# A change to a kernel

A Trainium2 kernel in raw Bass for eight cores. Each change is traced through the code before it is run; then its result is given, and at the end why.

## The inputs

From the reference program:

~~~python
D_MODEL = 1024
BATCH = 8
SEQ = 2048
DEPTH = 1
DEC_BATCH = 128
DEC_SEQ = 4
GM_WIDTH = D_MODEL
GM_HEADS = 8
GM_HEAD_DIM = GM_WIDTH // GM_HEADS
GM_CHUNK = 128
SSM_WIDTH = D_MODEL
SSM_HEAD_DIM = 64
SSM_HEADS = SSM_WIDTH // SSM_HEAD_DIM
SSM_GROUPS = 2
SSM_STATE = 128
SSM_CHUNK = 128
CONV_WIDTH = 4
CONV_DIM = SSM_WIDTH + 2 * SSM_GROUPS * SSM_STATE
MEM_LEN = 256
MEM_HEADS = 4
MEM_WIDTH = D_MODEL
MEM_HEAD_DIM = MEM_WIDTH // MEM_HEADS
MIX_WIDTH = GM_WIDTH + SSM_WIDTH + MEM_WIDTH
SPLIT_SIZES = (2 * GM_WIDTH, GM_WIDTH, SSM_WIDTH, CONV_DIM, SSM_HEADS, MEM_WIDTH, MEM_WIDTH)
IN_WIDTH = sum(SPLIT_SIZES)
SPLIT_POINTS = tuple(int(v) for v in np.cumsum(SPLIT_SIZES)[:-1])
EPS = 1e-6
def setup_inputs(seed: int = 0) -> dict:
    key = jax.random.key(seed)
    ks = jax.random.split(key, 26)
    f32 = jnp.float32
    def nrm(k, shape, scale):
        return jax.random.normal(k, shape, f32) * scale
    u_dt = jax.random.uniform(ks[14], (DEPTH, SSM_HEADS), f32)
    dt0 = jnp.exp(u_dt * (math.log(0.1) - math.log(0.001)) + math.log(0.001))
    return {
        'x_prompt': nrm(ks[0], (BATCH, SEQ, D_MODEL), 1.0),
        'x_sample': nrm(ks[1], (DEC_BATCH, DEC_SEQ, D_MODEL), 1.0),
        'mem_prompt': nrm(ks[2], (BATCH, MEM_LEN, D_MODEL), 1.0),
        'state_ssm': nrm(ks[3], (DEPTH, DEC_BATCH, SSM_HEADS, SSM_HEAD_DIM, SSM_STATE), 0.1),
        'state_conv': nrm(ks[4], (DEPTH, DEC_BATCH, CONV_WIDTH - 1, CONV_DIM), 1.0),
        'cache_mem_k': nrm(ks[5], (DEPTH, DEC_BATCH, MEM_LEN, MEM_HEADS, MEM_HEAD_DIM), 1.0),
        'cache_mem_v': nrm(ks[6], (DEPTH, DEC_BATCH, MEM_LEN, MEM_HEADS, MEM_HEAD_DIM), 1.0),
        'norm_g': 1.0 + nrm(ks[7], (DEPTH, D_MODEL), 0.02),
        'w_in': nrm(ks[8], (DEPTH, D_MODEL, IN_WIDTH), D_MODEL ** -0.5),
        'gm_norm_g': 1.0 + nrm(ks[9], (DEPTH, GM_WIDTH), 0.02),
        'gm_norm_b': nrm(ks[10], (DEPTH, GM_WIDTH), 0.02),
        'gm_w_spatial': nrm(ks[11], (DEPTH, GM_HEADS, GM_CHUNK, GM_CHUNK), 0.05),
        'gm_b_spatial': 1.0 + nrm(ks[12], (DEPTH, GM_HEADS, GM_CHUNK), 0.02),
        'conv_w': nrm(ks[13], (DEPTH, CONV_WIDTH, CONV_DIM), CONV_WIDTH ** -0.5),
        'conv_b': nrm(ks[15], (DEPTH, CONV_DIM), 0.02),
        'dt_bias': dt0 + jnp.log(-jnp.expm1(-dt0)),
        'a_log': jnp.log(jax.random.uniform(ks[16], (DEPTH, SSM_HEADS), f32, minval=1.0, maxval=16.0)),
        'd_skip': 1.0 + nrm(ks[17], (DEPTH, SSM_HEADS), 0.02),
        'ssm_norm_g': 1.0 + nrm(ks[18], (DEPTH, SSM_WIDTH), 0.02),
        'mem_norm_g': 1.0 + nrm(ks[19], (DEPTH, D_MODEL), 0.02),
        'w_mem_k': nrm(ks[20], (DEPTH, D_MODEL, MEM_WIDTH), D_MODEL ** -0.5),
        'w_mem_v': nrm(ks[21], (DEPTH, D_MODEL, MEM_WIDTH), D_MODEL ** -0.5),
        'w_out': nrm(ks[22], (DEPTH, MIX_WIDTH, D_MODEL), MIX_WIDTH ** -0.5),
        'final_norm_g': 1.0 + nrm(ks[23], (D_MODEL,), 0.02),
    }
~~~

## The kernel

This version passes the check below. Parts that the changes do not touch are left out, as marked.

~~~python
import numpy as np
import concourse.bass as bass
import concourse.mybir as mybir
from concourse.bass_utils import run_bass_kernel_spmd
F32 = mybir.dt.float32
BF16 = mybir.dt.bfloat16
AF = mybir.ActivationFunctionType
ALU = mybir.AluOpType
AX = mybir.AxisListType
NCORES = 8
EPS = 1e-6
TT = 2112
SMP = 2048
SPLITS = dict(u=0, v=1024, gate=2048, z=3072, xbc=4096, dt=5632, q=5648, mg=6672)
class Done:
# ... lines 16 to 30 left out
    def at(self, stage, *key):
        early = any(isinstance(k, int) and k < 0 for k in key)
        if self.known and not early and (self.eng, stage) + key not in self.table:
            raise KeyError((self.eng, stage) + key)
        return self.sem(stage), self.table.get((self.eng, stage) + key, 0)
    def last(self):
        return self.latest
class Waiter:
    def __init__(self, eng):
        self.eng, self.seen = eng, {}
    def wait_ge(self, sem, value):
        if value > self.seen.get(sem.name, 0):
            self.seen[sem.name] = value
            self.eng.wait_ge(sem, value)
class Banks:
    def __init__(self, table):
        self.table, self.until, self.turn = table, {}, {}
    def take(self, ring, key, *freed_by, n=1):
        k = self.turn.get(ring, 0)
        if k % n:
            k += 1
        b = ring[k % len(ring)]
        self.turn[ring] = k + n
        before = []
        for q in range(b, b + n):
            before += [d.at(*ev) for d, ev in self.until.get(q, [])]
            self.until[q] = list(freed_by)
        self.table[("bank",) + key] = b
        return b, before
    def of(self, *key):
        return self.table.get(("bank",) + key, 0)
def build(table):
# ... lines 63 to 87 left out
    mix = nc.alloc_sbuf_tensor("mix", [128, 24 * TT], BF16)
# ... lines 89 to 158 left out
    kT = mix[:, 0:2048].rearrange("p (c m) -> p c m", c=8)
# ... lines 160 to 171 left out
    late = top[0]
# ... lines 173 to 177 left out
    top[0] = late
# ... lines 179 to 191 left out
    bvv = alloc(2048, BF16).rearrange("p (i c) -> p i c", i=8)
    us2 = alloc(64); srs = [alloc(64) for i in range(2)]
    junk = hn[:, 14336:15360]; sG = hn[:, 15360:16384]; scb = hn[:, 16384:16512]; bmS = hn[:, 16512:16768]
    pS = h0T.rearrange("p (a m) -> p a m", a=4)[:, 0:2, :]
    mixf3 = mixf.rearrange("p (c t) -> p c t", c=24)
    sy, seR = mixf3[:, 4:12, 0:64], mixf3[:, 12:20, 0:64]
    P = Done(nc, "pe", table); D = Done(nc, "dve", table); A = Done(nc, "act", table); G = Done(nc, "pool", table)
    H = Done(nc, "load", table, 16); W = Done(nc, "weight", table, 16); O = Done(nc, "store", table, 16)
    ps = Banks(table)
    SEVEN = tuple(range(7)); PROJ = (0, 1, 2, 3); RB = (5, 6)
    BLOCKS = [("xbc", n) for n in range(5)] + [("z", 2), ("z", 3)] + [("mk", n) for n in range(4)] + [("mv", n) for n in range(4)] + \
             [("q", n) for n in range(4)] + [("mg", n) for n in range(4)] + [("v", n) for n in range(4)] + \
             [(k, n) for n in range(4) for k in ("u", "gate")]
    slot_of = {b: i % 5 for i, b in enumerate(BLOCKS)}
    occupant = {b: BLOCKS[i - 5] for i, b in enumerate(BLOCKS) if i >= 5}
    EARLY = {("xbc", 5): 0, ("z", 0): 1, ("z", 1): 2}
    def finished(kind, n):
        if kind in ("mk", "mv"):
            return P.at("mem", kind, n // 2, 1)
        if kind == "v":
# ... lines 212 to 215 left out
    def w_src(kind, n):
        if kind in ("mk", "mv"):
            return (w_mk if kind == "mk" else w_mv)[:, n * 256:(n + 1) * 256]
# ... lines 219 to 228 left out
        return W.at("early%d" % EARLY[(kind, n)], kind, n) if (kind, n) in EARLY else W.at("slot%d" % slot_of[(kind, n)], kind, n)
    def cols_of(q):
        return (q * 512, 512) if q < 4 else (SMP, 64)
    def piece(q):
        return (509 * q, 512) if q < 4 else (2036, TT - 2036)
    def given(q):
        return (0, 512) if q == 0 else (509 * q + 3, 509) if q < 4 else (2039, 9)
# ... lines 236 to 243 stand in the diff
        parts = [(p, n) for n in steps for p in ("front", "state", "out")]
        seq, done = [], 0
        for k, part in enumerate(parts):
            upto = len(units) * (k + 1) // len(parts)
            seq.append(part)
            seq += units[done:upto]
# ... lines 250 to 274 stand in the diff
            seq.append(("half", 2 + m // 2, m % 2))
            if m == 0:
                seq.append(("sdiag",))
            seq += [("stB", s) for s in range(16) if 7 * s // 5 + 1 == m]
            seq += [("values", v) for v in range(16) if 7 * v // 5 + 1 == m]
            seq += [("stA", s) for s in range(16) if 7 * s // 5 == m]
            if m == 22:
                seq.append(("ssum",))
        seq.append(("snorm",))
        return seq + [("half", i, half) for i in (14, 16, 15) for half in range(2)]
    SLOT_OUT = {i: k for k, i in enumerate(list(range(15)) + [16, 15])}
    def row_before(i):
        return [j for j in SLOT_OUT if SLOT_OUT[j] == SLOT_OUT[i] - 1][0]
    def sync_program(eng):
# ... lines 289 to 312 left out
        e.dma_start(out=o_conv_p, in_=stage_cp[0:3, :]).then_inc(*O.mark("conv", 0))
        sp.wait_ge(*D.at("tail", "cs", 2))
        e.dma_start(out=o_conv_s, in_=stage_cs[0:48, :]).then_inc(*O.mark("conv", 1))
        x = 0
        for kind, odst in (("mk", o_mk), ("mv", o_mv)):
            for n in range(2):
                for mt in range(2):
                    sp.wait_ge(*A.at("mem", kind, n, mt))
                    e.dma_start(out=odst[mt * 128:(mt + 1) * 128, n * 512:(n + 1) * 512], in_=kv_st[x % 2]).then_inc(*O.mark("mem%d" % (x % 2), x))
                    x += 1
        sp.wait_ge(*D.at("attn", 3, 3, "m", 1))
        sp.wait_ge(*P.at("ssd", 31, "yT"))
        sp.wait_ge(*D.at("ssd", 31, "gated"))
        sp.wait_ge(*D.at("ynorm", 0, 3, "scaled"))
# ... lines 327 to 330 left out
        for g in range(2):
            sp.wait_ge(*A.at("ssd", "final", g))
            e.dma_start(out=o_ssm_p[4 * g:4 * g + 4].rearrange("a p n -> p a n"), in_=fin[g].rearrange("p (a n) -> p a n", a=4)).then_inc(*O.mark("ssm"))
# ... lines 334 to 338 left out
        e.dma_start(out=o_gv, in_=vg[16 % 5][0:64, :]).then_inc(*O.mark("gv"))
        def residual_rows(i):
# ... lines 341 to 343 left out
            else:
                before = [j for j in SLOT_OUT if SLOT_OUT[j] == k - 3][0]
                sp.wait_ge(*O.at("y%d" % (k % 3), before))
            e.dma_start(out=xr[k % 3][:width(i), :], in_=x_s if i == 16 else x_p[i * 128:(i + 1) * 128, :]).then_inc(*H.mark("xr%d" % (k % 3), i))
        def finished_rows(i):
            k = SLOT_OUT[i] % 3
            sp.wait_ge(*D.at("out", i, "scaled"))
            e.dma_start(out=y_s if i == 16 else y_p[i * 128:(i + 1) * 128, :], in_=xr[k][:width(i), :]).then_inc(*O.mark("y%d" % k, i))
        def load_state(s, half):
            k = (2 * s + half) % 4
            if s >= 2:
                sp.wait_ge(*O.at("st%d" % k, s - 2, half))
            e.dma_start(out=h0[k].rearrange("p (a n) -> p a n", a=4), in_=st_ssm[s, 4 * half:4 * half + 4].rearrange("a p n -> p a n")).then_inc(*H.mark("h0_%d" % k, s, half))
        def store_state(s, half):
            k = (2 * s + half) % 4
            sp.wait_ge(*D.at("st", s, "new", half))
            e.dma_start(out=o_ssm_s[s, 4 * half:4 * half + 4].rearrange("a p n -> p a n"), in_=h0[k].rearrange("p (a n) -> p a n", a=4)).then_inc(*O.mark("st%d" % k, s, half))
# ... lines 361 to 364 left out
        order = sorted(SLOT_OUT, key=SLOT_OUT.get)
        def step_out(i):
            k = SLOT_OUT[i]
            finished_rows(order[k - 1])
            if k + 2 < 17:
                residual_rows(order[k + 2])
        for it in last_phase():
# ... lines 372 to 386 left out
        finished_rows(order[16])
        for stage in sorted(O.sems):
            sp.wait_ge(O.sems[stage], O.n[stage])
    def pool_program(eng):
# ... lines 391 to 406 left out
        def root(stage, i, col):
            L = width(i)
            po.wait_ge(*D.at("setup", "memset"))
            po.wait_ge(*(D.at("v", i, "var") if stage == "v" else D.at(stage, i, "ms")))
# ... lines 411 to 427 left out
        po.wait_ge(*A.at("mem", "kT", 1))
        po.wait_ge(*D.at("mem", "mv", 1, 1))
# ... lines 430 to 433 left out
        def load_keys(s):
            if s < 2:
                po.wait_ge(*P.at("gsetup", "bias", 1))
            else:
                po.wait_ge(*P.at("sk", s - 2, "kT", 1))
# ... lines 439 to 472 left out
        for it in last_phase():
# ... lines 474 to 488 left out
    def tensor_program(eng):
        pe = Waiter(eng)
        e = eng
        def take(ring_, key, *freed_by, n=1):
            b, before = ps.take(ring_, key, *freed_by, n=n)
            for ev in before:
                pe.wait_ge(*ev)
            return b
# ... lines 497 to 530 left out
        def project(kind, c, q, banks=PROJ):
            lo, n = piece(q) if kind == "xbc" else cols_of(q)
            pe.wait_ge(*loaded(kind, c // 2))
            w = wview(kind, c // 2)
            b = take(banks, (kind, c, q), (D, ("conv", c, q, "acc")) if kind == "xbc" else (A, ("proj", kind, c, q)))
            for t in range(q * 4, q * 4 + 4) if q < 4 else (16,):
                pe.wait_ge(*A.at("norm", t, "hnT"))
            for k in range(8):
                ins = e.matmul(bank(b)[:, 0:n], w[:, k, (c % 2) * 128:(c % 2) * 128 + 128], hnT[:, k, lo:lo + n], start=k == 0, stop=k == 7)
            ins.then_inc(*P.mark("proj", kind, c, q))
        def last_rows(half):
            b = take(SEVEN, ("xbc", "end", half), (A, ("proj", "xbc", "end", half)))
            for c in range(half * 6, half * 6 + 6):
                pe.wait_ge(*loaded("xbc", c // 2))
                w = wview("xbc", c // 2)
                lo, n = piece(4)
# ... lines 547 to 553 left out
        for q in range(4):
            for c in range(12):
                project("xbc", c, q, SEVEN)
# ... lines 557 to 560 left out
            for c in range(2):
                project("z", c, q, SEVEN)
# ... lines 563 to 567 left out
        for c in range(2):
            project("z", c, 4, SEVEN)
# ... lines 570 to 587 left out
        def conv_tails():
            pe.wait_ge(*A.at("proj", "xbc", "end", 1))
            for j in range(3):
                b = take(SEVEN, ("cp", j), (D, ("tail", "cp", j)))
                for c in range(4):
                    ins = e.transpose(bank(b)[0:3, c * 128:(c + 1) * 128], raw_e[:, 4 * j + c, 9:12], ident_f[:, :])
                ins.then_inc(*P.mark("tail", "cp", j))
            pe.wait_ge(*D.at("tail", "rows"))
            for j in range(3):
                b = take(SEVEN, ("cs", j), (D, ("tail", "cs", j)))
# ... lines 598 to 604 stand in the diff
                    cumulated()
                if (c, q) == (3, 0):
                    split_rows()
                if (c, q) == (3, 2):
                    conv_tails()
        def front(n):
            g, i = n // 16, n % 16
            t0 = i * 128
            b = take((4,), ("F", n), (A, ("ssd", n, "xsbm")), (D, ("ssd", n, "cbm")))
# ... lines 614 to 617 left out
            e.matmul(bank(b)[:, 384:512], bcT[:, 2 * g, t0:t0 + 128], bcT[:, 2 * g + 1, t0:t0 + 128], start=True, stop=True).then_inc(*P.mark("ssd", n, "front"))
# ... lines 619 to 623 left out
        def state(n):
# ... lines 625 to 627 left out
        def out(n):
            g, i = n // 16, n % 16
            t0 = i * 128
            b = take((7,), ("yT", n), (D, ("ssd", n, "gated")))
            pe.wait_ge(*D.at("ssd", n, "cTe"))
# ... lines 633 to 643 left out
        def memory_rows(kind, n, mt):
            b = take(PROJ, (kind, n, mt), (A, ("mem", kind, n, mt)), (D, ("mem", kind, n, mt)))
            for t in (17, 18):
                pe.wait_ge(*A.at("norm", t, "hnT"))
            for half in range(2):
                pe.wait_ge(*loaded(kind, 2 * n + half))
                w = wview(kind, 2 * n + half)
                for k in range(8):
                    ins = e.matmul(bank(b)[:, half * 256:(half + 1) * 256], memnT[:, k, mt * 128:(mt + 1) * 128], w[:, k, :], start=k == 0, stop=k == 7)
            ins.then_inc(*P.mark("mem", kind, n, mt))
        def keys_to_columns(n):
            b = take(PROJ, ("kT", n), (A, ("mem", "kT", n)))
            for mt in range(2):
                pe.wait_ge(*D.at("mem", "mk", n, mt))
            for c in range(4):
                for mt in range(2):
                    ins = e.transpose(bank_bf(b)[:, c * 256 + mt * 128:c * 256 + (mt + 1) * 128], kbf[:, mt, (4 * n + c) * 128:(4 * n + c + 1) * 128], ident_b[:, :])
            ins.then_inc(*P.mark("mem", "kT", n))
        front(0)
        for it in third_phase():
            if it[0] == "front":
                front(it[1] + 1)
            elif it[0] == "state":
                state(it[1])
            elif it[0] == "out":
                out(it[1])
            elif it[0] in ("mk", "mv"):
                memory_rows(*it)
            elif it[0] == "kT":
                keys_to_columns(it[1])
            else:
                project(*it)
        def scores(h, q):
            b = take(PROJ, ("s", h, q), (A, ("attn", h, q, "exp")), n=2)
            for cc in range(2):
                pe.wait_ge(*A.at("proj", "q", 2 * h + cc, q))
            pe.wait_ge(*G.at("mem", "moved"))
            for j in range(4):
                for cc in range(2):
                    ins = e.matmul(bank(b, 2)[:, j * 256:(j + 1) * 256], mixT[:, 16 + 2 * h + cc, q * 512 + j * 128:q * 512 + (j + 1) * 128], kT[:, 2 * h + cc, :],
                                   start=cc == 0, stop=cc == 1)
            ins.then_inc(*P.mark("attn", h, q, "s"))
        def turn(h, q):
            b = take(PROJ, ("pT", h, q), (A, ("attn", h, q, "pT")))
            pe.wait_ge(*D.at("attn", h, q, "p"))
            for j in range(4):
                for mt in range(2):
                    ins = e.transpose(bank_bf(b)[:, mt * 512 + j * 128:mt * 512 + (j + 1) * 128], pb[:, j * 256 + mt * 128:j * 256 + (mt + 1) * 128], ident_b[:, :])
            ins.then_inc(*P.mark("attn", h, q, "pT"))
        def attend(h, q):
            pe.wait_ge(*A.at("attn", h, q, "pT"))
            for cc in range(2):
                b = take(PROJ, ("o", h, q, cc), (D, ("attn", h, q, "m", cc)))
                for mt in range(2):
                    ins = e.matmul(bank(b), v_tm[:, mt, (2 * h + cc) * 128:(2 * h + cc + 1) * 128], pTb[:, mt * 512:(mt + 1) * 512], start=mt == 0, stop=mt == 1)
                ins.then_inc(*P.mark("attn", h, q, "o", cc))
        def mean_squares(g, q):
            lo, n = cols_of(q)
            b = take(PROJ, ("ms", g, q), (A, ("ynorm", g, q, "ln")))
            pe.wait_ge(*A.at("ynorm", g, q, "sq"))
            for c in range(4):
                ins = e.matmul(bank(b)[:, 0:n], ones_b[:, :], SQ[g][:, c * n:(c + 1) * n], start=c == 0, stop=c == 3)
            ins.then_inc(*P.mark("ynorm", g, q))
        for it in fourth_phase():
            if it[0] == "front":
                if it[1] < 31:
                    front(it[1] + 1)
            elif it[0] == "state":
                state(it[1])
            elif it[0] == "out":
                out(it[1])
            elif it[0] == "scores":
                scores(*it[1:])
            elif it[0] == "turn":
# ... lines 718 to 724 stand in the diff
            else:
                project(*it)
        for g in range(2):
            pe.wait_ge(*D.at("ssd", 15 + 16 * g, "hT"))
            b = take(SEVEN, ("final", g), (A, ("ssd", "final", g)))
            for a in range(4):
                ins = e.transpose(bank(b)[:, a * 128:(a + 1) * 128], hT[:, g * 512 + a * 128:g * 512 + (a + 1) * 128], ident_f[:, :])
            ins.then_inc(*P.mark("ssd", "final", g))
        def gmlp_setup(part):
            if part == 0:
                pe.wait_ge(*H.at("gmlp"))
                for half in range(2):
# ... lines 737 to 780 left out
        def sample_keys(s):
            pe.wait_ge(*W.at("K%d" % (s % 2), s))
            for hb in range(2):
                b = take(SEVEN, ("kTs", s, hb), (A, ("sk", s, "kT", hb)))
                for c in range(4):
                    for mt in range(2):
                        ins = e.transpose(bank_bf(b)[:, c * 256 + mt * 128:c * 256 + (mt + 1) * 128], Kb[s % 2][:, mt, (4 * hb + c) * 128:(4 * hb + c + 1) * 128], ident_b[:, :])
                ins.then_inc(*P.mark("sk", s, "kT", hb))
        def sample_scores(s):
            b = take(SEVEN, ("ss", s), (D, ("sk", s, "s")))
            for hb in range(2):
                pe.wait_ge(*A.at("sk", s, "kT", hb))
            for c in range(8):
                pe.wait_ge(*A.at("proj", "q", c, 4))
            for mt in range(2):
                for h in range(4):
                    for cc in range(2):
                        ins = e.matmul(bank(b)[:, mt * 16 + h * 4:mt * 16 + h * 4 + 4], kTs[:, 2 * h + cc, mt * 128:(mt + 1) * 128],
                                       mixT[:, 16 + 2 * h + cc, SMP + 4 * s:SMP + 4 * s + 4], start=cc == 0, stop=cc == 1)
            ins.then_inc(*P.mark("sk", s, "s"))
        for n in range(4):
            for cc in range(2):
                for q in range(5):
                    project("u", 2 * n + cc, q, SEVEN)
# ... lines 805 to 808 left out
            for cc in range(2):
                for q in range(5):
                    project("gate", 2 * n + cc, q, SEVEN)
# ... lines 812 to 822 left out
        def mixed_ready(i):
# ... lines 824 to 826 left out
            for g in range(2):
                pe.wait_ge(*D.at("ynorm", g, q, "scaled"))
            if q < 4:
                for h in range(4):
                    pe.wait_ge(*D.at("attn", h, q, "m", 1))
# ... lines 832 to 834 left out
        def first_tiles(k0, k1):
            if k0 == 0:
                mixed_ready(0)
                for i in range(2):
                    for half in range(2):
                        bs[i, half] = take(PROJ, ("out", i, half), (D, ("out", i, "res", half)))
# ... lines 841 to 847 left out
        def half_tile(i, half):
            L = width(i)
            mixed_ready(i)
            b = take(PROJ, ("out", i, half), (D, ("out", i, "res", half)))
# ... lines 852 to 854 left out
        def sample_softmax(part):
            if part == 0:
                b = take((4, 5), ("sT",), (A, ("sv", "exp")))
                pe.wait_ge(*D.at("sk", 15, "s"))
                for half in range(2):
                    for mt in range(2):
                        ins = e.transpose(bank(b)[:, half * 256 + mt * 128:half * 256 + (mt + 1) * 128], S_all[:, mt, half * 128:(half + 1) * 128], ident_f[:, :])
                ins.then_inc(*P.mark("sv", "s"))
            else:
                b = take((4, 5), ("spT",), (A, ("sv", "pT")))
                pe.wait_ge(*D.at("sv", "p"))
                for half in range(2):
                    for mt in range(2):
                        ins = e.transpose(bank_bf(b)[:, mt * 256 + half * 128:mt * 256 + (half + 1) * 128], pS[:, half, mt * 128:(mt + 1) * 128], ident_b[:, :])
                ins.then_inc(*P.mark("sv", "pT"))
        def sample_values(s):
            if s == 0:
                take((6,), ("so",), (D, ("sv", "o")))
                pe.wait_ge(*A.at("sv", "pT"))
            pe.wait_ge(*W.at("V%d" % (s % 2), s))
            for c in range(8):
                for mt in range(2):
                    ins = e.matmul(bank(6)[:, c * 64 + 4 * s:c * 64 + 4 * s + 4], Vb[s % 2][:, mt, c * 128:(c + 1) * 128],
                                   pTs[:, mt, s * 16 + (c // 2) * 4:s * 16 + (c // 2) * 4 + 4], start=mt == 0, stop=mt == 1)
# ... lines 879 to 940 left out
        for it in last_phase():
# ... lines 942 to 963 left out
            elif it[0] == "snorm":
                for g in range(2):
                    b = take((4, 5), ("ms", g, 4), (A, ("ynorm", g, 4, "ln")))
                    pe.wait_ge(*A.at("ynorm", g, 4, "sq"))
                    for c in range(4):
                        ins = e.matmul(bank(b)[:, 0:64], ones_b[:, :], h0b[:, g * 256 + c * 64:g * 256 + (c + 1) * 64], start=c == 0, stop=c == 3)
                    ins.then_inc(*P.mark("ynorm", g, 4))
    def vector_program(eng):
# ... lines 972 to 1006 left out
        def mean(t):
            L = width(t)
            dv.wait_ge(*A.at("norm", t, "ss"))
            e.tensor_scalar(st[:L, 4 * (t % 3) + 1:4 * (t % 3) + 2], st[:L, 4 * (t % 3):4 * (t % 3) + 1], 1.0 / 1024, EPS, ALU.mult, ALU.add).then_inc(*D.mark("norm", t, "ms"))
# ... lines 1011 to 1024 left out
        mean(0)
        for t in range(4):
            if t < 3:
                mean(t + 1)
# ... lines 1029 to 1032 left out
        for q in range(4):
            for c in range(12):
# ... lines 1035 to 1043 left out
                if c in (0, 2, 4, 6) and 4 * q + 4 + c // 2 <= 18:
                    mean(4 * q + 4 + c // 2)
# ... lines 1046 to 1117 left out
        def front(n):
            g, i = n // 16, n % 16
            dv.wait_ge(*P.at("ssd", n, "front"))
# ... lines 1121 to 1123 left out
            e.tensor_tensor(cbm[:, :], bank(ps.of("F", n))[:, 384:512], utri_b[:, :], ALU.mult).then_inc(*D.mark("ssd", n, "cbm"))
# ... lines 1125 to 1127 left out
            e.tensor_tensor(head3(xdtE[n % 2]), head3(xsbm[n % 2][:, 0:512]), wgt[:, i, g * 8:g * 8 + 8].unsqueeze(2).to_broadcast([128, 8, 64]), ALU.mult).then_inc(*D.mark("ssd", n, "xdtE"))
# ... lines 1129 to 1134 left out
        def products(n):
# ... lines 1136 to 1138 left out
            e.tensor_tensor(head3(Gd[n % 2]), head3(Gd[n % 2]), cbm[:, :].unsqueeze(1).to_broadcast([128, 8, 128]), ALU.mult).then_inc(*D.mark("ssd", n, "Gcb"))
            e.tensor_tensor(head3(eR[n % 2]), head3(eR[n % 2]), bcT[:, 2 * g + 1, i * 128:(i + 1) * 128].unsqueeze(1).to_broadcast([128, 8, 128]), ALU.mult).then_inc(*D.mark("ssd", n, "cTe"))
        def state(n):
# ... lines 1142 to 1152 left out
        def out(n):
# ... lines 1154 to 1158 left out
            e.tensor_tensor(y, bank(ps.of("yT", n)).rearrange("p (c l) -> p c l", c=4), y, ALU.mult).then_inc(*D.mark("ssd", n, "gated"))
        front(0)
        products(0)
        for it in third_phase():
            if it[0] == "front":
                front(it[1] + 1)
            elif it[0] == "state":
                state(it[1])
# ... lines 1167 to 1169 left out
            elif it[0] in ("mk", "mv"):
                kind, n, mt = it
                dv.wait_ge(*P.at("mem", kind, n, mt))
                dst = (kbf if kind == "mk" else vm_a)[:, mt, n * 512:(n + 1) * 512]
                e.tensor_copy(dst, bank(ps.of(kind, n, mt))).then_inc(*D.mark("mem", kind, n, mt))
        def attention_max(h, q):
            dv.wait_ge(*P.at("attn", h, q, "s"))
            dv.wait_ge(*A.at("attn", h, q - 2, "exp") if q > 1 else A.at("attn", h - 1, q + 2, "exp"))
            e.tensor_reduce(st[:, 16 + 4 * (q % 2):20 + 4 * (q % 2)], bank(ps.of("s", h, q), 2).rearrange("p (j m) -> p j m", j=4), AX.X, ALU.max, negate=True).then_inc(*D.mark("attn", h, q, "max"))
        def attention_share(h, q):
            sums = st[:, 24 + 4 * (q % 2):28 + 4 * (q % 2)]
            dv.wait_ge(*A.at("attn", h, q, "exp"))
# ... lines 1182 to 1184 left out
            e.tensor_tensor(p3, p3, sums.unsqueeze(2).to_broadcast([128, 4, 256]), ALU.mult).then_inc(*D.mark("attn", h, q, "p"))
        def attention_gate(h, q):
            for cc in range(2):
                dv.wait_ge(*P.at("attn", h, q, "o", cc))
                dv.wait_ge(*A.at("proj", "mg", 2 * h + cc, q))
                e.tensor_tensor(mixT[:, 16 + 2 * h + cc, q * 512:(q + 1) * 512], bank(ps.of("o", h, q, cc)), mgb[h % 2][:, cc, q * 512:(q + 1) * 512], ALU.mult).then_inc(*D.mark("attn", h, q, "m", cc))
        def group_scale(g, q):
            lo, n = cols_of(q)
            dv.wait_ge(*A.at("ynorm", g, q, "rstd"))
# ... lines 1194 to 1197 left out
            ins.then_inc(*D.mark("ynorm", g, q, "scaled"))
        for it in fourth_phase():
            if it[0] == "front":
                if it[1] < 31:
                    front(it[1] + 1)
            elif it[0] == "state":
                state(it[1])
            elif it[0] == "out":
                if it[1] < 31:
                    products(it[1] + 1)
                out(it[1])
            elif it[0] == "scores":
                attention_max(*it[1:])
            elif it[0] == "turn":
                attention_share(*it[1:])
            elif it[0] == "attend":
                attention_gate(*it[1:])
            elif it[0] == "mean":
                group_scale(*it[1:])
        def gmlp_setup(part):
            if part == 0:
                for half in range(2):
                    dv.wait_ge(*P.at("gsetup", "gmw", half))
                    e.tensor_tensor(wf[:, half * 512:(half + 1) * 512].rearrange("p (h t) -> p h t", h=4), bank(ps.of("gmw", half)).rearrange("p (h t) -> p h t", h=4),
# ... lines 1222 to 1246 left out
        def layer_scale(i):
# ... lines 1248 to 1251 left out
            dv.wait_ge(*P.at("attn", 3, 3, "o", 1))
            dv.wait_ge(*P.at("ssd", 31, "yT"))
            dv.wait_ge(*D.at("ynorm", 1, 3, "scaled"))
# ... lines 1255 to 1318 left out
        def final_norm(i):
# ... lines 1320 to 1323 left out
            e.tensor_scalar(st[:L, c + 1:c + 2], st[:L, c:c + 1], 1.0 / 1024, EPS, ALU.mult, ALU.add).then_inc(*D.mark("out", i, "ms"))
# ... lines 1325 to 1327 left out
        def sample_softmax(part):
            if part == 0:
                dv.wait_ge(*P.at("sv", "s"))
                dv.wait_ge(*D.at("attn", 3, 3, "p"))
                e.tensor_reduce(st[:, 16:18], bank(ps.of("sT")).rearrange("p (a m) -> p a m", a=2), AX.X, ALU.max, negate=True).then_inc(*D.mark("sv", "max"))
            else:
                dv.wait_ge(*A.at("sv", "exp"))
# ... lines 1335 to 1377 left out
        for it in last_phase():
# ... lines 1379 to 1389 left out
            elif it[0] == "values":
                if it[1] == 15:
                    dv.wait_ge(*P.at("sv", "o", 15))
                    dv.wait_ge(*A.at("proj", "mg", 7, 4))
# ... lines 1394 to 1404 left out
            elif it[0] == "ssum":
# ... lines 1406 to 1413 left out
                e.tensor_tensor(mixT[:, 8:16, SMP:TT], sy, mixT[:, 8:16, SMP:TT], ALU.mult).then_inc(*D.mark("ss", "gated"))
            elif it[0] == "snorm":
                for g in range(2):
                    dv.wait_ge(*A.at("ynorm", g, 4, "rstd"))
# ... lines 1418 to 1420 left out
                    ins.then_inc(*D.mark("ynorm", g, 4, "scaled"))
        final_norm(15)
    def scalar_program(eng):
        ac = Waiter(eng)
# ... lines 1425 to 1463 left out
        def evacuate(kind, c, q):
            lo, n = cols_of(q)
            src = bank(ps.of(kind, c, q))[:, 0:n]
            ac.wait_ge(*P.at("proj", kind, c, q))
            if kind == "z":
                if c < 4:
                    ac.wait_ge(*D.at("setup", "sc", 1))
                    ac.wait_ge(*D.at("setup", "cols"))
                    if c == 3:
                        ac.wait_ge(*D.at("norm", 18, "scaled"))
                else:
                    ac.wait_ge(*P.at("dt", "T", 2))
                    ac.wait_ge(*P.at("proj", "z", 3, 4))
                e.activation(mixT[:, 8 + c, lo:lo + n], src, AF.Silu).then_inc(*A.mark("proj", kind, c, q))
            elif kind == "q":
                if c < 4:
                    ac.wait_ge(*O.at("conv", 1))
                    ac.wait_ge(*A.at("conv", 11, 3, "act"))
                else:
                    ac.wait_ge(*G.at("mem", "moved"))
                    for x in range(2):
                        ac.wait_ge(*O.at("mem%d" % x, 6 + x))
                e.mul(mixT[:, 16 + c, lo:lo + n], src, 0.0625).then_inc(*A.mark("proj", kind, c, q))
            elif kind == "mg":
                h = c // 2
                if q == 4:
                    dst = mgS[:, c, :]
                else:
                    dst = mgb[h % 2][:, c % 2, lo:lo + n]
# ... lines 1493 to 1499 stand in the diff
                ac.wait_ge(*D.at("v", 16, "gv"))
                ac.wait_ge(*O.at("gv"))
                ac.wait_ge(*D.at("gmlp", c - 2, q, "out"))
                e.activation(ua[:, c % 2, lo:lo + n], src, AF.Gelu).then_inc(*A.mark("proj", kind, c, q))
            else:
                k = 5 * c + q - 3
                if k >= 0:
                    ac.wait_ge(*D.at("gmlp", k // 5, k % 5, "ug"))
                e.activation(sg[(5 * c + q) % 3][:, 0:n], src, AF.Silu).then_inc(*A.mark("proj", kind, c, q))
        for q in range(4):
# ... lines 1510 to 1520 left out
            for c in range(2):
                evacuate("z", c, q)
        for c in range(9, 12):
            convolved(c, 3)
        dtv, tmpA, tmpB = dtw
        ac.wait_ge(*H.at("consts"))
        e.activation(hv[:, 16:32], hv[:, 16:32], AF.Exp).then_inc(*A.mark("setup", "a"))
        for half in range(2):
# ... lines 1529 to 1535 stand in the diff
                    ac.wait_ge(*D.at("dt", "abs"))
                    e.activation(tmpA, tmpA, AF.Exp, scale=-1.0).then_inc(*A.mark("step"))
                    after()
                    e.activation(tmpA, tmpA, AF.Ln, bias=1.0).then_inc(*A.mark("dt", "ln1p"))
                    ac.wait_ge(*D.at("dt", "floor"))
                    e.activation(tk[1], tmpB, AF.Ln).then_inc(*A.mark("dt", "lnd"))
# ... lines 1542 to 1558 left out
        def front(n):
            ac.wait_ge(*P.at("ssd", n, "front"))
# ... lines 1561 to 1564 left out
            e.copy(xsbm[n % 2][:, :], bank_bf(ps.of("F", n))[:, 0:640]).then_inc(*A.mark("ssd", n, "xsbm"))
# ... lines 1566 to 1570 left out
        def state(n):
# ... lines 1572 to 1576 left out
        def memory_rows(kind, n, mt):
            x = stages[0]
            stages[0] += 1
            ac.wait_ge(*P.at("mem", kind, n, mt))
            ac.wait_ge(*D.at("mem", kind, n, mt))
            ac.wait_ge(*A.at("conv", 11, 3, "act"))
            if x >= 2:
                ac.wait_ge(*O.at("mem%d" % (x % 2), x - 2))
            e.copy(kv_st[x % 2], bank(ps.of(kind, n, mt))).then_inc(*A.mark("mem", kind, n, mt))
        def keys_to_columns(n):
            ac.wait_ge(*P.at("mem", "kT", n))
            e.copy(kT_a[:, 4 * n:4 * n + 4, :], bank_bf(ps.of("kT", n)).rearrange("p (c m) -> p c m", c=4)).then_inc(*A.mark("mem", "kT", n))
        front(0)
        state(0)
        exponents(0)
        for it in third_phase():
            if it[0] == "front":
                front(it[1] + 1)
            elif it[0] == "state":
                exponents(it[1] + 1)
                state(it[1] + 1)
            elif it[0] in ("mk", "mv"):
                memory_rows(*it)
            elif it[0] == "kT":
                keys_to_columns(it[1])
            elif it[0] in ("z", "q"):
                evacuate(*it)
        def exp_scores(h, q):
            ac.wait_ge(*D.at("attn", h, q, "max"))
            ac.wait_ge(*P.at("attn", h, q - 1, "pT") if q > 0 else P.at("attn", h - 1, 3, "pT"))
            ac.wait_ge(*D.at("attn", h, q - 2, "p") if q > 1 else D.at("attn", h - 1, q + 2, "p"))
            ac.wait_ge(*P.at("mem", "mv", 1, 1))
            for j in range(4):
                ins = e.activation(pb[:, j * 256:(j + 1) * 256], bank(ps.of("s", h, q), 2)[:, j * 256:(j + 1) * 256], AF.Exp,
                                   bias=st[:, 16 + 4 * (q % 2) + j:17 + 4 * (q % 2) + j], accum_out=st[:, 24 + 4 * (q % 2) + j:25 + 4 * (q % 2) + j])
            ins.then_inc(*A.mark("attn", h, q, "exp"))
        def turned(h, q):
            ac.wait_ge(*P.at("attn", h, q, "pT"))
            ac.wait_ge(*(P.at("attn", h, q - 1, "o", 1) if q > 0 else P.at("attn", h - 1, 3, "o", 1)))
            e.copy(pTb, bank_bf(ps.of("pT", h, q))).then_inc(*A.mark("attn", h, q, "pT"))
# ... lines 1617 to 1623 stand in the diff
            ac.wait_ge(*P.at("ynorm", g, q))
            ac.wait_ge(*D.at("ynorm", g, q - 1, "scaled"))
            e.activation(RS[g], bank(ps.of("ms", g, q)), AF.Ln, bias=eps_c[:, :], scale=1.0 / 512).then_inc(*A.mark("ynorm", g, q, "ln"))
            after()
            e.activation(RS[g], RS[g], AF.Exp, scale=-0.5).then_inc(*A.mark("ynorm", g, q, "rstd"))
        for it in fourth_phase():
            if it[0] == "front":
                if it[1] < 31:
                    front(it[1] + 1)
            elif it[0] == "state":
                if it[1] < 31:
                    exponents(it[1] + 1)
                    state(it[1] + 1)
            elif it[0] == "scores":
                if it[2] == 0:
                    exp_scores(*it[1:])
            elif it[0] == "turn":
                turned(*it[1:])
                if it[2] < 3:
                    exp_scores(it[1], it[2] + 1)
            elif it[0] == "square":
# ... lines 1645 to 1651 stand in the diff
        for g in range(2):
            ac.wait_ge(*P.at("ssd", "final", g))
            e.copy(fin[g], bank(ps.of("final", g))).then_inc(*A.mark("ssd", "final", g))
        for i in range(17):
            L = width(i)
            for half in range(2):
                ac.wait_ge(*P.at("v", i, half))
# ... lines 1659 to 1661 left out
                if i == 3:
                    ac.wait_ge(*O.at("ssm"))
# ... lines 1664 to 1666 left out
        def sample_keys(s):
            for hb in range(2):
                ac.wait_ge(*P.at("sk", s, "kT", hb))
                ac.wait_ge(*P.at("sk", s - 1, "s"))
                ac.wait_ge(*D.at("v", 16, "gv"))
                e.copy(kTs[:, 4 * hb:4 * hb + 4, :], bank_bf(ps.of("kTs", s, hb)).rearrange("p (c m) -> p c m", c=4)).then_inc(*A.mark("sk", s, "kT", hb))
        for n in range(4):
            for cc in range(2):
                for q in range(5):
                    evacuate("u", 2 * n + cc, q)
                    if q == 1:
                        sample_keys(4 * n + cc)
            for cc in range(2):
                for q in range(5):
                    evacuate("gate", 2 * n + cc, q)
# ... lines 1682 to 1691 left out
        def sample_softmax(part):
            if part == 0:
# ... lines 1694 to 1697 left out
                ins.then_inc(*A.mark("sv", "exp"))
            else:
                ac.wait_ge(*P.at("sv", "pT"))
                ac.wait_ge(*P.at("gmlp", 7, 3))
                e.copy(pTs[:].rearrange("p m s -> p (m s)"), bank_bf(ps.of("spT"))[:, 0:512]).then_inc(*A.mark("sv", "pT"))
# ... lines 1703 to 1728 left out
        for it in last_phase():
# ... lines 1730 to 1744 left out
            elif it[0] == "ssum":
                ac.wait_ge(*D.at("ss", "gated"))
                ac.wait_ge(*P.at("st", 15, "h0T"))
                for g in range(2):
                    e.activation(h0b[:, g * 256:(g + 1) * 256].rearrange("p (c t) -> p c t", c=4), mixT[:, 8 + 4 * g:12 + 4 * g, SMP:TT], AF.Square).then_inc(*A.mark("ynorm", g, 4, "sq"))
            elif it[0] == "snorm":
                for g in range(2):
                    ac.wait_ge(*P.at("ynorm", g, 4))
                    e.activation(srs[g], bank(ps.of("ms", g, 4))[:, 0:64], AF.Ln, bias=eps_c[:, :], scale=1.0 / 512).then_inc(*A.mark("ynorm", g, 4, "ln"))
                    after()
                    e.activation(srs[g], srs[g], AF.Exp, scale=-0.5).then_inc(*A.mark("ynorm", g, 4, "rstd"))
# ... lines 1756 to 1778 left out
def kernel(x_prompt, x_sample, mem_prompt, state_ssm, state_conv, cache_mem_k, cache_mem_v,
# ... lines 1780 to 1783 left out
    A = lambda a: np.ascontiguousarray(np.asarray(a, dtype=f))
# ... lines 1785 to 1800 left out
    for c in range(NCORES):
# ... lines 1802 to 1810 left out
        in_maps.append(m)
# ... lines 1812 to 1824 left out
~~~

## The check

Each version is built for the chip and then run in the instruction-level simulator with its race detector on. The run must end, and the outputs must be finite and agree with the reference within bounds. A version can fail by a data race, a semaphore race, a deadlock, NaN or inf, wrong values, a read of memory that it has not written, or a refusal by the build. The simulator fills memory that was never written with NaN and refuses most reads of bytes that still belong to an earlier tile.

## Change 1, to the kernel above

~~~diff
--- before.py
+++ after.py
@@ -236,8 +236,7 @@
     def width(i):
         return 64 if i == 16 else 128
     def third_phase():
-        units = [("z", c, q) for c in range(4, 8) for q in range(5)]
-        units += [("mk", n, mt) for n in range(2) for mt in range(2)] + [("kT", 0, 0), ("kT", 1, 0)] + [("mv", n, mt) for n in range(2) for mt in range(2)]
+        units = [("mk", n, mt) for n in range(2) for mt in range(2)] + [("kT", 0, 0), ("kT", 1, 0)] + [("mv", n, mt) for n in range(2) for mt in range(2)]
         units += [("q", c, q) for c in range(4) for q in range(5)]
         return spread(units, range(16))
     def spread(units, steps):
@@ -250,25 +249,50 @@
             done = upto
         return seq
     def fourth_phase():
-        seq = []
+        def gates(h, cc):
+            return [("mg", 2 * h + cc, q) for q in range(5)] + [("gated", 2 * h + cc)]
+        def queries(h, cc, *qs):
+            return [("q", 2 * h + cc, q) for q in qs]
+        def norms(g, q):
+            return [("square", g, q), ("mean", g, q)]
+        def F(n):
+            return [("front", n)]
+        def S(n):
+            return [("state", n)]
+        def O(n):
+            return [("out", n)]
+        seq = F(16) + gates(0, 0) + S(16) + norms(0, 0) + O(16) + F(17) + norms(0, 1) + gates(0, 1) + S(17) + norms(0, 2) + O(17) + norms(0, 3)
+        free = [18, 21, 24, 28, 32]
         for h in range(4):
-            units = [("mg", 2 * h + cc, q) for cc in range(2) for q in range(5)]
-            seq += spread(units, range(16 + 4 * h, 18 + 4 * h))
-            fill = []
-            if h in (0, 1):
-                fill = [("q", 4 + 2 * h + cc, q) for cc in range(2) for q in range(5)]
-            if h == 2:
-                fill = [f for q in range(4) for f in (("square", 0, q), ("mean", 0, q))]
-            if h == 3:
-                fill = [f for q in range(3) for f in (("square", 1, q), ("mean", 1, q))]
-            fill = fill + [None] * (10 - len(fill))
-            at = [("scores", h, 0), 0, ("scores", h, 1), ("front", 18 + 4 * h), 1, ("turn", h, 0), 2, ("attend", h, 0), 3, ("scores", h, 2), ("state", 18 + 4 * h), 4,
-                  ("turn", h, 1), ("out", 18 + 4 * h), ("attend", h, 1), 5, ("scores", h, 3), ("front", 19 + 4 * h), 6, ("turn", h, 2), 7,
-                  ("attend", h, 2), 8, ("state", 19 + 4 * h), ("turn", h, 3), 9, ("out", 19 + 4 * h), ("attend", h, 3)]
-            for a in at:
-                a = fill[a] if isinstance(a, int) else a
-                seq += [a] if a else []
-        return seq + [("square", 1, 3)]
+            steps = [x for n in range(free[h], free[h + 1]) for x in (F(n), S(n), O(n))]
+            fill = [[] for k in range(10)]
+            if h < 2:
+                fill = [queries(h + 2, 0, 0, 1), queries(h + 2, 0, 2, 3), [], gates(h + 1, 0), queries(h + 2, 0, 4), queries(h + 2, 1, 0, 1), queries(h + 2, 1, 2, 3), [], gates(h + 1, 1), queries(h + 2, 1, 4)]
+            elif h == 2:
+                fill = [[], [], [], gates(3, 0), [], [], [], gates(3, 1), [], []]
+            else:
+                fill = [norms(1, 0), [], [], norms(1, 1), [], [], norms(1, 2), [], [], []]
+            work = [[("scores", h, 0)], [("scores", h, 1)], [("turn", h, 0)], [("attend", h, 0)], [("scores", h, 2)], [("turn", h, 1)], [("attend", h, 1)],
+                    [("scores", h, 3)], [("turn", h, 2)], [("attend", h, 2)], [("turn", h, 3)], [("attend", h, 3)]]
+            done = 0
+            for k, piece in enumerate(work):
+                seq += piece
+                upto = len(steps) * (k + 1) // len(work)
+                for x in steps[done:upto]:
+                    seq += x
+                done = upto
+                seq += fill[k] if k < 10 else []
+        seq, late = seq + [("square", 1, 3)], []
+        order = []
+        for it in seq:
+            if it[0] == "gated":
+                late.append(it)
+                continue
+            order.append(it)
+            if it[0] in ("state", "front", "turn", "square") and late:
+                order += late
+                late = []
+        return order
     def last_phase():
         seq = [("softmax", 0), ("first", 0, 5), ("softmax", 1), ("first", 5, 10), ("sfront", 0), ("first", 10, 17), ("sfront", 1), ("first", 17, 24), ("sfront", 2)]
         for m in range(24):
@@ -598,7 +622,7 @@
                 for c in range(4):
                     ins = e.transpose(bank(b)[0:48, c * 128:(c + 1) * 128], tail_s[:, (4 * j + c) * 48:(4 * j + c + 1) * 48], ident_f[:, :])
                 ins.then_inc(*P.mark("tail", "cs", j))
-        for c in range(2, 4):
+        for c in range(2, 8):
             for q in range(5):
                 project("z", c, q, SEVEN)
                 if (c, q) == (2, 1):
@@ -718,7 +742,7 @@
                 turn(*it[1:])
             elif it[0] == "attend":
                 attend(*it[1:])
-            elif it[0] == "square":
+            elif it[0] in ("square", "gated"):
                 pass
             elif it[0] == "mean":
                 mean_squares(*it[1:])
@@ -1493,7 +1517,7 @@
                     ac.wait_ge(*P.at("ssd", 15, "yT"))
                     ac.wait_ge(*D.at("ssd", 15, "cTe"))
                     ac.wait_ge(*D.at("attn", h - 2, 3, "m", 1))
-                    if h == 3:
+                    if h == 1:
                         ac.wait_ge(*D.at("ynorm", 0, 3, "scaled"))
                 e.activation(dst, src, AF.Silu).then_inc(*A.mark("proj", kind, c, q))
             elif kind == "u":
@@ -1529,7 +1553,7 @@
             last_rows(half)
         for c in range(2):
             evacuate("z", c, 4)
-        for c in range(2, 4):
+        for c in range(2, 8):
             for q in range(5):
                 evacuate("z", c, q)
                 if (c, q) == (2, 0):
@@ -1617,7 +1641,10 @@
         def squared(g, q):
             for i in range(4):
                 ac.wait_ge(*D.at("ssd", 16 * g + 4 * q + i, "gated"))
-            ac.wait_ge(*D.at("attn", 1 + g, 3, "m", 1))
+            if g == 0:
+                ac.wait_ge(*D.at("ssd", 15, "cTe"))
+            else:
+                ac.wait_ge(*D.at("attn", 2, 3, "m", 1))
             ac.wait_ge(*P.at("ynorm", g, q - 1))
             e.activation(SQ[g].rearrange("p (c t) -> p c t", c=4), mixT[:, 8 + 4 * g:12 + 4 * g, q * 512:(q + 1) * 512], AF.Square).then_inc(*A.mark("ynorm", g, q, "sq"))
         def factors(g, q):
@@ -1645,7 +1672,10 @@
                 squared(*it[1:])
             elif it[0] == "mean":
                 factors(*it[1:])
-            elif it[0] in ("mg", "q"):
+            elif it[0] == "gated":
+                for q in range(5):
+                    evacuate("mg", it[1], q)
+            elif it[0] == "q":
                 evacuate(*it)
         ac.wait_ge(*P.at("ssd", 31, "yT"))
         ac.wait_ge(*D.at("ssd", 31, "hT"))
~~~

### Trace

1. The hunks, in order.
 - `third_phase`: drops the 20 z units with c 4..7; units are now mk, kT, mv, q.
 - `fourth_phase`: new order; mg blocks become five `("mg", c, q)` items plus one `("gated", c)`, which the last loop delays; `norms(0, q)` move to the front; q blocks for heads 2 and 3 are spread over heads 0 and 1.
 - PE z loop: `range(2, 8)`, banks SEVEN instead of PROJ for c 4..7.
 - PE dispatch: `gated` does nothing.
 - ACT mg evacuation: the wait for `ynorm 0 3 scaled` moves from h == 3 to h == 1.
 - ACT z loop: `range(2, 8)`.
 - ACT `squared`: for g == 0 waits on `D ssd 15 cTe`; for g == 1 on `attn 2 3 m 1`.
 - ACT dispatch: mg is evacuated only at `gated`, five pieces at once; q as before.

2. Are all items still produced once? z: c 4..7 now run on both engines in the c loop, q 0..4, the same order on PE and ACT. mg: `gates(0, 0)`, `gates(0, 1)`, then `gates(h + 1, 0/1)` for h = 0, 1 and `gates(3, 0/1)` at h == 2, so c 0..7. q: `queries(h + 2, ...)` gives c 4..7, with q 0,1 / 2,3 / 4 for each cc, so all five. Chunks: 16 and 17 up front, then `free` = 18, 21, 24, 28, 32 covers 18..31. norms: (0, 0..3), (1, 0..2), then `("square", 1, 3)`. No mark with those names is lost.

3. Does a local name break something? Inside `fourth_phase`, `O`, `late` and the loop name `piece` shadow outer names, but only in that function, which calls none of the outer ones. This closes there.

4. z with c >= 4 on ACT waits `P.at("dt", "T", 2)` and `P.at("proj", "z", 3, 4)`. The second is issued by PE in the loop just before c = 4. The first is issued by a hook whose lines are partly left out. The passing order had these waits after that loop, and the printed hooks sit at c <= 3; whether "T" 2 is marked before the c = 4 projections cannot be read here. The weights of z 2 and 3 lie in BLOCKS before mk, so the loads need nothing later.

5. The mg items and their banks. PE's `project` has default `banks=PROJ`, with `PROJ = (0, 1, 2, 3)`, and takes `take(banks, (kind, c, q), ... (A, ("proj", kind, c, q)))`. In `Banks.take`, `b = ring[k % len(ring)]` with k rising by one per take, and `before += [d.at(*ev) for d, ev in self.until.get(q, [])]`.
 Five consecutive mg items make five takes from a ring of four. If the first takes bank 0, the next take 1, 2, 3, and the fifth takes bank 0 again. Its wait is then on `A ("proj", "mg", c, 0)`, the evacuation of the first piece. This holds for any starting bank. So PE cannot get past `("mg", c, 4)` until ACT has evacuated `("mg", c, 0)`.

6. When does ACT evacuate it? Only at `("gated", c)`: `for q in range(5): evacuate("mg", it[1], q)`. The last loop puts `gated` in `late` and appends it after the next item whose kind is in `("state", "front", "turn", "square")`. The trigger is appended first, then `order += late`. So ACT does the trigger's work before the evacuation, while PE meets the trigger only after `("mg", c, 4)`. Question: does ACT's work for the trigger need PE's part of the same item?

7. First trip: F(16), `gates(0, 0)`, S(16). The trigger is `("state", 16)`. ACT does `exponents(17)` and `state(17)`; PE has issued front(17) before the gates, while PE's state(16) comes after. The bodies of ACT's `exponents` and `state` are left out, so whether `state(17)` waits for PE's state(16) cannot be read. It stays open.
 Second trip: `gates(0, 1)` is followed by S(17), the same case.

8. Middle trip, h = 0. `steps` has nine entries: F18 S18 O18 F19 S19 O19 F20 S20 O20. `upto = 9 * (k + 1) // 12` gives 0, 1, 2, 3, 3, 4, 5, 6, 6, 7, 8, 9 for k = 0..11. Laid out:
 - k = 0: scores 0 0, q items.
 - k = 1: scores 0 1, F18, q items.
 - k = 2: turn 0 0, S18.
 - k = 3: attend 0 0, O18, then `fill[3] = gates(1, 0)`: mg 2 with q 0..4, and `gated 2`.
 - k = 4: scores 0 2, no step (upto stays 3), then `("q", 4, 4)`.
 - k = 5: turn 0 1, F19.
 After `gated 2`, the items scores and q are not triggers. The first trigger is `("turn", 0, 1)`, so the order is mg 2 0..4, scores 0 2, q 4 4, turn 0 1, gated 2, front 19.

9. Follow both queues there. ACT skips the mg and scores items (`exp_scores` only when `it[2] == 0`). Then comes `evacuate("q", 4, 4)`, which waits for `P.at("proj", "q", 4, 4)`. PE issues that projection after mg 2 4. ACT is thus already stopped one item before the turn.
 PE: mg 2 q 0..3 issue, and the fifth take waits for `A ("proj", "mg", 2, 0)`. That mark is made by ACT in `gated 2`, after q 4 4 and after `turned(0, 1)`, whose first line is `ac.wait_ge(*P.at("attn", h, q, "pT"))`. PE makes that mark in `turn(0, 1)`, also after mg 2 4.
 So PE at mg 2 4 waits for ACT's evacuation; ACT waits at q 4 4 for PE's projection of q 4 4; PE, which issues its queue in order, stands before it. The cycle closes.

10. Could a count release it early? `at` returns the value recorded for that very mark. The A "proj" value for mg 2 0 is reached only when that evacuation itself adds to the count, because ACT makes its "proj" marks in queue order. The P "proj" value for q 4 4 likewise includes mg 2 4, which is blocked. `Waiter.seen` skips a wait only if a value as high was already waited for, and none was. Nothing releases either side.

11. A later place shows the same: h = 1 has the same nine-step pattern, and `gates(2, 0)` is followed by scores 1 2, q items and turn 1 1. At h = 2, with twelve steps, one per k, `gates(3, 0)` is followed by scores 2 2 and then step S25 (k = 4), a state trigger. These come after the stop of step 9.

12. Remaining hunks. `squared` for g = 0 waits for `ssd` 4q + i gated with 4q + 3 <= 15, all from the third phase. The mg wait for h == 1 on `ynorm 0 3 scaled` has its norms(0, 3) item before `gates(1, 0)`, so DVE reaches it. Which buffers SQ and RS alias is left out; no finding there.

13. Weighing. The cycle at mg 2 4 holds on every schedule, since both queues run in order and both waits are printed; the possible stop at S(16) would only come sooner and be of the same kind. Any race on aliased SQ buffers would be less certain. The forecast is a deadlock: PE waits for the evacuation of the first mg piece while ACT waits for PE work queued behind the fifth.

Verdict before the run: it deadlocks (chance of passing: 4 in 100).

### Result

The version deadlocked.

~~~text
DeadlockException: Deadlock detected!
simulate(): machine quiescent with 5 timeline(s) still parked — deadlock:
  Core 0: DVE waits for PE, PE waits for ACT, ACT waits for DVE.
  Core 0: DVE is stuck at I-8456 (EventSemaphore, just before kernel.py:1176): pe_ssd (Sem126) is 68 and must be >= 69. PE I-2436 (Matmult, kernel.py:651) would add 1, but comes 10 instructions after I-2426, where PE is stuck; 61 more instructions would add to it.
  Core 0: PE is stuck at I-2426 (EventSemaphore, just before kernel.py:563): act_proj (Sem119) is 62 and must be >= 63. ACT I-10490 (Activation, kernel.py:1522) would add 1, but comes 3 instructions after I-10487, where ACT is stuck; 139 more instructions would add to it.
  Core 0: ACT is stuck at I-10487 (EventSemaphore, just before kernel.py:1599): dve_ssd (Sem128) is 120 and must be >= 121. DVE I-8457 (TensorTensor, kernel.py:1176) would add 1, but comes 1 instruction after I-8456, where DVE is stuck; 103 more instructions would add to it.
  Core 0: SP is stuck at I-11798 (EventSemaphore, just after kernel.py:345): dve_attn (Sem137) is 0 and must be >= 64. DVE I-8513 (TensorReduce, kernel.py:1202) would add 1, but comes 57 instructions after I-8456, where DVE is stuck; 63 more instructions would add to it.
  Core 0: PL is stuck at I-11490 (EventSemaphore, just before kernel.py:430): pe_proj (Sem107) is 114 and must be >= 140. PE I-2434 (Matmult, kernel.py:563) would add 1, but comes 8 instructions after I-2426, where PE is stuck; 135 more instructions would add to it.
~~~

## Trying a fix

The message closes the loop that step 7 left open. Value 63 of act_proj is the first gate piece: 40 z, 2 end and 20 q evacuations make 62. PE needs it for the fifth mg take from PROJ. ACT stands in an ssd wait, likely state(17), for DVE's and PE's state(16), behind that take. The fault is order += late, which puts gated behind its trigger. A repair must evacuate where the five pieces stand. The same ring hides two more loops: scores(h, q+1) keeps two banks until ACT's turn(h, q) item. Two q takes in fill[1] bring turn(h, 0) onto those banks; gates(3, 1) in fill[7] does so too. At most one take may stand between those scores and that turn.

~~~diff
--- before.py
+++ after.py
@@ -268,7 +268,7 @@
             fill = [[] for k in range(10)]
             if h < 2:
-                fill = [queries(h + 2, 0, 0, 1), queries(h + 2, 0, 2, 3), [], gates(h + 1, 0), queries(h + 2, 0, 4), queries(h + 2, 1, 0, 1), queries(h + 2, 1, 2, 3), [], gates(h + 1, 1), queries(h + 2, 1, 4)]
+                fill = [queries(h + 2, 0, 0, 1), queries(h + 2, 0, 2), queries(h + 2, 0, 3), gates(h + 1, 0), queries(h + 2, 0, 4), queries(h + 2, 1, 0, 1), queries(h + 2, 1, 2, 3), [], gates(h + 1, 1), queries(h + 2, 1, 4)]
             elif h == 2:
-                fill = [[], [], [], gates(3, 0), [], [], [], gates(3, 1), [], []]
+                fill = [[], [], [], gates(3, 0), [], [], [], [], gates(3, 1), []]
             else:
                 fill = [norms(1, 0), [], [], norms(1, 1), [], [], norms(1, 2), [], [], []]
@@ -283,15 +283,5 @@
                 done = upto
                 seq += fill[k] if k < 10 else []
-        seq, late = seq + [("square", 1, 3)], []
-        order = []
-        for it in seq:
-            if it[0] == "gated":
-                late.append(it)
-                continue
-            order.append(it)
-            if it[0] in ("state", "front", "turn", "square") and late:
-                order += late
-                late = []
-        return order
+        return seq + [("square", 1, 3)]
     def last_phase():
         seq = [("softmax", 0), ("first", 0, 5), ("softmax", 1), ("first", 5, 10), ("sfront", 0), ("first", 10, 17), ("sfront", 1), ("first", 17, 24), ("sfront", 2)]
~~~

ACT now reaches gated without any PE work behind mg c 4, so the fifth take is released by the first piece's evacuation. Scores leave two banks: one q takes the third and turn the fourth; both gate blocks of each head stand where no scores await exp. The blocks remain grouped and the early z and norms remain. The risk is a race, hidden so far, on left-out aliases of SQ, RS or mixT; waits and space totals are unchanged. Passing is somewhat likelier than failing. Chance of passing: 66 in 100.

The patched version passed the check.

The run confirms that the patched order ends without deadlock or race (not run on a chip). The patch cures the fault and gives up the delay of `gated` behind its trigger. "must evacuate where the five pieces stand" is too strong: at the first gate block a fifth take from a ring with a free bank would also do. At `gates(1, 0)` that alone would not help, since scores 0 2, q 4 4 and turn 0 1 take from the same four banks before `gated 2` is served. `gates(3, 1)` would already stop at its own third take, before the turn. The two moves in `fill` were not tested alone, and the naming of `state(17)` rests on left-out lines.

## Why change 1 failed

The rule comes from `take` and `Banks.take`: a take waits for the bank's previous user, and PE issues in program order. What frees the bank must therefore need no PE work behind the take. The old kernel evacuated each mg piece as its own item.

The hidden faults, read from the code and shown by no run, break the same rule. ACT runs `exp_scores(it[1], it[2] + 1)` only after `turned`, so scores(h, q + 1) hold two of four banks until turn(h, q) has been served. One take and the turn's own fill the other two banks; one more take meets the held pair. The old order put only one filler number between such scores and the turn.

A chip would hang too (not run): the Trainium skill's page "Debugging Trainium Hangs" counts an unsatisfiable set of semaphore waits as a cause.

The trace in hindsight. Steps 5 and 6 decided it: five takes on four banks, with the evacuation after the trigger. The mechanism is right, but step 13 rested the forecast on mg 2 4. The stop met is the sooner one that it allowed for, at the first gate block.

Step 7 left S(16) open because the bodies of `state` are left out; the message's chain from ACT through DVE to PE bears the dependence out. The doubt in step 4 about "T" 2 closes as well, since 62 includes all 40 z marks.

Steps 8 to 10 passed over the scores' banks. With two q items after scores 0 1, turn 0 0 would have stopped PE before mg 2 was reached, so the cycle of step 9 would not have been met even without the stop at S(16). The claim in step 13 that the cycle at mg 2 4 holds on every schedule is therefore false. Step 11 likewise passed over `gates(3, 1)` between scores 2 3 and turn 2 2. The SQ and RS aliasing of step 12 stays unread in the code; the patched version ran with no race reported.

To carry over. When evacuations are batched behind a later item, count the takes issued before that item, and its own from the same ring, against the bank ring, together with the banks that earlier items still hold. If they exceed it, check whether the item's own waits, through any engine, need work queued behind the blocked take.
